# A change to a kernel

A Trainium2 kernel in raw Bass. Each change is traced through the code before it is run; then its result is given, and at the end why.

## The inputs

From the reference program:

~~~python
D_MODEL = 1024
BATCH = 1
SEQ = 512
DEPTH = 2
N_MIXERS = 2
CHUNK = 128
GMLP_WIDTH = D_MODEL
GMLP_GROUPS = 8
GMLP_GROUP_DIM = GMLP_WIDTH // GMLP_GROUPS
RWKV_HEAD = 64
RWKV_HEADS = D_MODEL // RWKV_HEAD
DECAY_LORA = 64
AAA_LORA = 64
MV_LORA = 32
GATE_LORA = 160
D_FF = 4 * D_MODEL
N_A = (DEPTH + 1) // 2
N_B = DEPTH // 2
N_VRES = max(N_B - 1, 0)
ALPHA = (2.0 * DEPTH) ** 0.25
BETA = (8.0 * DEPTH) ** -0.25
LN_EPS = 1e-5
GN_EPS = 64e-5
kernel_name = 'hybrid_gmlp_rwkv7_deepnorm_trunk'
~~~

The reference program's inputs, by name, type and shape:

~~~text
x: float32 [1, 512, 1024]
ln1_g: float32 [2, 1024]
ln1_b: float32 [2, 1024]
ln2_g: float32 [2, 1024]
ln2_b: float32 [2, 1024]
ffn_w1: float32 [2, 1024, 4096]
ffn_w2: float32 [2, 4096, 1024]
gm_w_in: float32 [1, 1024, 2048]
gm_vn_g: float32 [1, 1024]
gm_vn_b: float32 [1, 1024]
gm_ws: float32 [1, 8, 128, 128]
gm_bs: float32 [1, 8, 128]
gm_w_out: float32 [1, 1024, 1024]
rw_mu: float32 [1, 6, 1024]
rw_w_rkv: float32 [1, 3, 1024, 1024]
rw_w0: float32 [1, 1024]
rw_w1: float32 [1, 1024, 64]
rw_w2: float32 [1, 64, 1024]
rw_a0: float32 [1, 1024]
rw_a1: float32 [1, 1024, 64]
rw_a2: float32 [1, 64, 1024]
rw_g1: float32 [1, 1024, 160]
rw_g2: float32 [1, 160, 1024]
rw_k_k: float32 [1, 1024]
rw_k_a: float32 [1, 1024]
rw_r_k: float32 [1, 16, 64]
rw_gn_g: float32 [1, 1024]
rw_gn_b: float32 [1, 1024]
rw_w_o: float32 [1, 1024, 1024]
rw_v0: float32 [0, 1024]
rw_v1: float32 [0, 1024, 32]
rw_v2: float32 [0, 32, 1024]
~~~

## The kernel

This version passes the check below. Parts that the changes do not touch are left out, as marked.

~~~python
import math
from contextlib import ExitStack
import concourse.bass as bass
from concourse import mybir
P = 128
SLOTS = 4
LN_EPS = 1e-5
GN_EPS = 64e-5
BASE = 8
LEVELS = (8, 16, 32, 64)
ALU = mybir.AluOpType
ACT = mybir.ActivationFunctionType
# ... lines 13 to 17 left out
        self.sem, self.n = sem, 0
# ... lines 19 to 22 left out
class Step:
    def __init__(self, i, c):
        self.i, self.c, self.half = i, c, c % 2
        self.t = i + c // 2 if c >= 2 else i
    def nth(self, per_step, k):
        return self.i * (2 * per_step) + (self.c * per_step + k)
    def loaded(self):
        return self.i * 16 + (self.c // 2 + 1) * 16
def trunk(nc, x, ln1_g, ln1_b, ln2_g, ln2_b, ffn_w1, ffn_w2, gm_w_in, gm_vn_g, gm_vn_b, gm_ws, gm_bs,
          gm_w_out, rw_mu, rw_w_rkv, rw_w0, rw_w1, rw_w2, rw_a0, rw_a1, rw_a2, rw_g1, rw_g2, rw_k_k,
          rw_k_a, rw_r_k, rw_gn_g, rw_gn_b, rw_w_o, out):
    _, S, D = x.shape
    depth, _, FF = ffn_w1.shape
    GROUPS = gm_ws.shape[1]
    TT, KT, FT = S // P, D // P, FF // P
    ALPHA = (2.0 * depth) ** 0.25
    HALF = D // 2
    HEADS, N = rw_r_k.shape[1:]
    LORA, GLORA = rw_w1.shape[2], rw_g1.shape[2]
    HH = HEADS // 2
# ... lines 43 to 61 left out
    first_slab, first_act, at, act_at = {}, {}, 0, 0
    for name, kind, count, _ in stream:
        first_slab[name] = at
# ... lines 65 to 68 left out
    with ExitStack() as ctx:
        here = [(nc.sbuf_base + 31) // 32 * 32]
# ... lines 71 to 79 left out
        place = {}
        def sem(name):
            return ctx.enter_context(nc.semaphore(name))
        raw = sb("raw", [P, SLOTS, D])
        w_hi = sb("w_hi", [P, SLOTS, D], F32R)
        w_lo = sb("w_lo", [P, SLOTS, D], F32R)
        a_hi = sb("a_hi", [P, SLOTS, S], F32R)
        a_lo = sb("a_lo", [P, SLOTS, S], F32R)
        PAD = 8
        xT = sb("xT", [P, KT, PAD + S])
        x_tok = sb("x_tok", [P, TT, D])
        xT_hi = sb("xT_hi", [P, KT, S], F32R)
        xT_lo = sb("xT_lo", [P, KT, S], F32R)
# ... lines 93 to 106 left out
        cursor = [0, 0]
        def over(name, shape):
            size = 4
            for n in shape[1:]:
                size *= n
            where, cursor[0] = cursor[0], cursor[0] + (size + 31) // 32 * 32
            assert cursor[0] <= cursor[1], name
            return sb(name, shape, at=where)
        cursor[:] = place["big"] + (FT * S - 4 * D) * 4, place["gains"]
        k_k, k_a, r_k = (over(name, [P, D]) for name in ("k_k", "k_a", "r_k"))
# ... lines 117 to 120 left out
        keep_level = [over(f"keep_level{b}", [P, P]) for b in LEVELS]
# ... lines 122 to 140 left out
        early = over("early", [P, 2, 4, HALF])
        late = over("late", [P, 2, 2, HALF])
        SIG, AA, KK, RR = range(4)
        GG, VV = range(2)
        tok_ar = over("tok_ar", [P, 2, HALF])
# ... lines 146 to 166 stand in the diff
        gn = sb("gn", [P, 2, D], at=place["gains"])
        mu = sb("mu", [P, 6, KT])
        mu_rows = sb("mu_rows", [6 * KT, P])
        halves = sb("halves", [P, 2])
        select = sb("select", [P, BASE])
        decays = sb("decays", [P, 2, PAIRS, 2])
        small = sb("small", [P, 9, HH])
        SQ, NORM, RNORM, YSUM, YVAR, YSTD, YR, BONUS = range(8)
# ... lines 175 to 186 stand in the diff
        bank = [ctx.enter_context(nc.psum_tensor(f"bank{b}", [P, S], F32)) for b in range(8)]
        raw_in = [sem(f"raw_in{j}") for j in range(SLOTS)]
        w_hi_ready, w_lo_ready, slab_used = sem("w_hi_ready"), sem("w_lo_ready"), sem("slab_used")
        a_hi_ready, a_lo_ready = sem("a_hi_ready"), sem("a_lo_ready")
        tile_summed = sem("tile_summed")
        bank_read = sem("bank_read")
        squared = sem("squared")
        v_read = sem("v_read")
        x_in, gains_in, ws_arrived, bs_arrived = sem("x_in"), sem("gains_in"), sem("ws_arrived"), sem("bs_arrived")
        ident_ready, ws_masked, wsT_summed, wsT_ready = sem("ident_ready"), sem("ws_masked"), sem("wsT_summed"), sem("wsT_ready")
        x_turned, xT_ready, xT_split = sem("x_turned"), sem("xT_ready"), sem("xT_split")
# ... lines 198 to 202 left out
        lora_mixed, lora_used, lora_summed, low_ready = sem("lora_mixed"), sem("lora_used"), sem("lora_summed"), sem("low_ready")
        bank_projected, proj_read = sem("bank_projected"), sem("proj_read")
        stage_out = [sem("stage_out0"), sem("stage_out1")]
        x_mixed, ones_ready, masks_ready, state_zero = sem("x_mixed"), sem("ones_ready"), sem("masks_ready"), sem("state_zero")
        early_in, late_in = [sem("early_in0"), sem("early_in1")], [sem("late_in0"), sem("late_in1")]
        late_used = sem("late_used")
        cum_summed, lx_ready, exp_ready = sem("cum_summed"), sem("lx_ready"), sem("exp_ready")
        kk_scaled, kk_squared, ss_ready, norm_ready, k_ready = (
            sem("kk_scaled"), sem("kk_squared"), sem("ss_ready"), sem("norm_ready"), sem("k_ready"))
# ... lines 212 to 217 stand in the diff
        mu_in, mu_turned, mu_ready = sem("mu_in"), sem("mu_turned"), sem("mu_ready")
        y_summed, s_summed, state_ready = sem("y_summed"), sem("s_summed"), sem("state_ready")
        yc_ready, yq_ready, yvar_ready, ystd_ready, yr_ready, bonus_ready, y_done = (
            sem("yc_ready"), sem("yq_ready"), sem("yvar_ready"), sem("ystd_ready"), sem("yr_ready"),
            sem("bonus_ready"), sem("y_done"))
        prep_linked, end_linked, pool_linked, rk_scaled = (
            sem("prep_linked"), sem("end_linked"), sem("pool_linked"), sem("rk_scaled"))
        y_turned, yT_ready = sem("y_turned"), sem("yT_ready")
        STEPS = 2 * TT
# ... lines 227 to 234 left out
        def _(sp):
            sp.dma_start(x_tok[:], x[0].rearrange("(t p) n -> p t n", p=P)).then_inc(x_in, 16)
            def load(name, source, i, j):
                n0 = first_slab[name]
                if n0 + j >= SLOTS or not isinstance(i, int) or i > 0:
                    sp.wait_ge(w_lo_ready, i * SLOTS + (n0 + j - SLOTS + 1))
                dst = raw[:, j, :]
                if dict((s[0], s[1]) for s in stream)[name] == "columns":
                    dst = dst.rearrange("p (k c) -> p k c", c=P)
                sp.dma_start(dst, source(i * SLOTS + j)).then_inc(raw_in[j], 16)
            def load_early(t, half):
                sp.dma_start(early[:, half, :, :],
                             proj[0:4, t, :, half * HALF:(half + 1) * HALF].rearrange("u p n -> p u n")
                             ).then_inc(early_in[half], 16)
            def load_late(t, half):
                sp.dma_start(late[:, half, :, :],
                             proj[4:6, t, :, half * HALF:(half + 1) * HALF].rearrange("u p n -> p u n")
                             ).then_inc(late_in[half], 16)
            for name, _, count, source in stream:
# ... lines 254 to 260 stand in the diff
                                load_early(0, 1)
                                for z in range(2):
# ... lines 263 to 265 left out
                                with sp.Fori(1, TT) as t:
                                    for half in range(2):
                                        sp.wait_ge(bonus_ready, t * 2 + (half - 1))
# ... lines 269 to 281 left out
        def _(pool):
# ... lines 283 to 301 left out
            def then(instruction):
                pool.wait_ge(pool_done, done.inc(instruction))
            def keep(out, compare, pattern, base, by_partition):
                then(nc.gpsimd.affine_select(out=out, in_=out, compare_op=compare, fill=0.0, base=base,
                                             pattern=pattern, channel_multiplier=by_partition))
            then(nc.gpsimd.memset(keep_before[:], 1.0))
            keep(keep_before[:, 0, :], ALU.is_gt, [[1, P]], 0, -1)
            keep(keep_before[:, 1, :], ALU.is_ge, [[1, P]], 0, -1)
            then(nc.gpsimd.memset(keep_block[:], 1.0))
            blocks = keep_block[:].rearrange("p (m c) -> p m c", c=BASE)
            keep(blocks, ALU.is_ge, [[-BASE, P // BASE], [0, BASE]], 0, 1)
# ... lines 313 to 322 stand in the diff
            keep(cumulate[MID:P, :], ALU.is_ge, [[1, P]], -MID, -1)
            then(nc.gpsimd.memset(halves[:], 0.0))
            then(nc.gpsimd.memset(halves[0:MID, 0:1], DECAY))
            nc.gpsimd.memset(halves[MID:P, 1:2], DECAY).then_inc(masks_ready, 1)
            pool.wait_ge(masks_ready, 1)
# ... lines 328 to 333 stand in the diff
                pool.wait_ge(k_ready, n.nth(1, 1))
                nc.gpsimd.tensor_tensor(rk[:], early[:, half, RR, :], early[:, half, KK, :], ALU.mult
                                        ).then_inc(rk_scaled, 1)
                pool.wait_ge(rk_scaled, n.nth(1, 1))
                nc.gpsimd.tensor_tensor(rk[:], rk[:], r_k[:, col], ALU.mult).then_inc(rk_ready, 1)
            def finish(s):
                half, col = s.half, slice(s.half * HALF, (s.half + 1) * HALF)
                def link(k, instruction):
                    instruction.then_inc(pool_linked, 1)
                    pool.wait_ge(pool_linked, s.nth(5, k))
                def heads(ap):
                    return ap.rearrange("p (h n) -> p h n", n=N)
# ... lines 346 to 352 stand in the diff
                link(2, nc.gpsimd.tensor_tensor(heads(yc[:]), heads(yc[:]), per_head(YR), ALU.mult))
                link(3, nc.gpsimd.tensor_tensor(yc[:], yc[:], gn[:, 0, col], ALU.mult))
                link(4, nc.gpsimd.tensor_tensor(yc[:], yc[:], gn[:, 1, col], ALU.add))
                link(5, nc.gpsimd.tensor_tensor(yc[:], yc[:], bonus_v[:], ALU.add))
# ... lines 357 to 366 stand in the diff
            low_groups(first_slab["rw_out"] // SLOTS, SLABS // SLOTS)
        @block.scalar
        def _(act):
# ... lines 370 to 380 left out
            def round_weights(i, j, n0):
                n0, j = n0 + j // SLOTS * SLOTS, j % SLOTS
                act.wait_ge(raw_in[j], i * 16 + 16 * (n0 // SLOTS + 1))
                if not isinstance(i, int) or n0 + i * SLOTS >= SLOTS:
                    act.wait_ge(slab_used, i * SLOTS + (n0 + j - SLOTS + 1))
                nc.scalar.activation(w_hi[:, j, :], raw[:, j, :], ACT.Copy).then_inc(w_hi_ready, 1)
            AHEAD = 2
            def ahead(i, j, n0):
                if isinstance(i, int) and n0 + i * SLOTS + j + AHEAD >= SLABS:
                    return
                round_weights(i, j + AHEAD, n0)
            def row_product(name, count, source, wait_source=None):
                n0 = first_slab[name]
                def group(i, aheads):
                    for j in range(SLOTS):
                        if j < aheads:
                            ahead(i, j, n0)
                        if wait_source is not None:
                            wait_source(i * SLOTS + j)
                        nc.scalar.activation(a_hi[:, j, :], source(i * SLOTS + j), ACT.Copy).then_inc(a_hi_ready, 1)
                if count == KT:
                    group(0, SLOTS)
                else:
                    with act.Fori(0, count // SLOTS - 1) as i:
                        group(i, SLOTS)
                group(count // SLOTS - 1, AHEAD)
# ... lines 407 to 432 stand in the diff
            for t in range(TT):
                turned(0, t)
            for h in range(2):
                act.wait_ge(wsT_summed, h + 1)
                nc.scalar.activation(wsT[:, 4 * h:4 * h + 4, :], bank[6 + h][:].rearrange("p (g t) -> p g t", t=P),
                                     ACT.Copy).then_inc(wsT_ready, 1)
# ... lines 439 to 452 left out
            for f in range(KT):
                n0 = first_slab["u"]
                ahead(f // SLOTS, f % SLOTS, n0)
                if f in (1, 2, 3, 4):
                    std_of(0, f - 1)
                act.wait_ge(slab_used, n0 + f + 1)
# ... lines 459 to 465 stand in the diff
                                    (lg1[:], rw_g1[0].rearrange("(k p) n -> p k n", p=P)),
                                    (lw2[0:LORA, :], rw_w2[0]), (lw2[LORA:LORA + 1, :], rw_w0),
                                    (la2[0:LORA, :], rw_a2[0]), (la2[LORA:LORA + 1, :], rw_a0),
                                    (lg2[:], rw_g2[0, 0:P]), (lg2b[:], rw_g2[0, P:GLORA])):
# ... lines 470 to 484 stand in the diff
                row_product(f"down{layer}", FT, lambda k: big[:, k, :])
            load_gains(2, ln2_g[0:1], ln2_b[0:1])
            mlp(0, KT, loads_between=True)
# ... lines 488 to 525 left out
            for u, name in enumerate(products):
                n0 = first_slab[name]
# ... lines 528 to 544 left out
            def decays_of(n):
                act.wait_ge(lx_ready, n.nth(1, 1))
                nc.scalar.activation(decays[:, n.half], bank[5][:, 0:2 * PAIRS].rearrange("p (a b) -> p a b", b=2),
                                     ACT.Exp).then_inc(exp_ready, 1)
                nc.scalar.activation(p_prev[:], p_prev[:], ACT.Exp).then_inc(exp_ready, 1)
                nc.scalar.activation(p_inv[:], bank[4][:], ACT.Exp, scale=-1.0).then_inc(exp_ready, 1)
                nc.scalar.activation(p_mid[:], bank[4][:], ACT.Exp).then_inc(exp_ready, 1)
# ... lines 552 to 563 left out
            def iteration(q, s, n):
# ... lines 565 to 568 left out
                for z in range(STAGES):
                    if z in ON_ACT:
                        for g in range(2):
                            act.wait_ge(inv_summed, q.nth(2 * STAGES, 2 * z + g + 1))
                            nc.scalar.activation(inverse[q.half][z][3][:, 4 * g:4 * g + 4, :],
                                                 bank[2 * (z % 2) + g][:].rearrange("p (h t) -> p h t", t=P), ACT.Copy
                                                 ).then_inc(inv_copied, 1)
                    if s and z == 0:
                        copy_x(s)
# ... lines 578 to 588 stand in the diff
            decays_of(Step(0, 0))
# ... lines 590 to 597 left out
            act.wait_ge(late_used, STEPS)
            next_weights("value", KT)
            load_gains(3, ln1_g[1:2], ln1_b[1:2])
            for t in range(TT):
                for h in range(2):
                    act.wait_ge(y_turned, 2 * t + h + 1)
                    nc.scalar.activation(yT[:, 4 * h:4 * h + 4, t * P:(t + 1) * P],
                                         bank[2 * t + h][:].rearrange("p (k t) -> p k t", t=P), ACT.Copy
# ... lines 606 to 612 stand in the diff
        @block.vector
        def _(dve):
            done = Tally(dve_done)
            def then(instruction):
                dve.wait_ge(dve_done, done.inc(instruction))
# ... lines 618 to 647 left out
            def residual_norm(name, which, times, split=True):
                dve.wait_ge(gains_in, 32 * (which + 2))
                product = [s[0] for s in stream if s[1] == "rows"].index(name)
                for t in range(TT):
                    if t < TT - 1:
                        dve.wait_ge(tile_summed, product * (TT - 1) + t + 1)
                    else:
                        dve.wait_ge(slab_used, first_slab[name] + dict((s[0], s[2]) for s in stream)[name])
                    for h in range(2):
                        y = x_tok[:, t, h * HALF:(h + 1) * HALF]
                        last = done.inc(nc.vector.scalar_tensor_tensor(y, y, ALPHA, bank[2 * t + h][:],
                                                                       ALU.mult, ALU.add))
# ... lines 660 to 676 stand in the diff
            dve.wait_ge(gains_in, 32)
# ... lines 678 to 691 left out
            groups(KT, lambda i, j: low_of(i, j, first_act["gm_out"], lambda k: gatedT[:, k, :]))
            residual_norm("gm_out", 0, 1)
            def mlp(layer, up_before):
                def square(i, j):
                    dve.wait_ge(bank_read, i * SLOTS + (up_before + j + 1))
                    nc.vector.tensor_tensor(big[:, i * SLOTS + j, :], relu[:, j % 2, :], relu[:, j % 2, :],
                                            ALU.mult).then_inc(squared, 1)
                groups(FT, square)
                groups(FT, lambda i, j: low_of(i, j, first_act[f"down{layer}"], lambda k: big[:, k, :]))
# ... lines 701 to 733 left out
            def per_head(k):
# ... lines 735 to 741 stand in the diff
            def scale_kk(n):
                dve.wait_ge(early_in[n.half], n.loaded())
                nc.vector.tensor_tensor(kkn[:], early[:, n.half, KK, :], k_k[:, n.half * HALF:(n.half + 1) * HALF],
                                        ALU.mult).then_inc(kk_scaled, 1)
            def sum_kk(n):
                dve.wait_ge(kk_squared, n.nth(1, 1))
                nc.vector.tensor_reduce(small[:, SQ, :], by_head(scratch[:]), AX.X, ALU.add).then_inc(ss_ready, 1)
            def decay_before(n):
                dve.wait_ge(cum_summed, n.nth(1, 1))
                nc.vector.scalar_tensor_tensor(p_prev[:], early[:, n.half, SIG, :], -DECAY, bank[4][:],
                                               ALU.mult, ALU.add).then_inc(lx_ready, 1)
            def normalise_kk(n):
                dve.wait_ge(norm_ready, n.nth(1, 1))
# ... lines 755 to 769 stand in the diff
                nc.vector.tensor_tensor(tok_ar[:, A_, :], kkn[:], p_prev[:], ALU.mult).then_inc(tok_ready, 1)
                dve.wait_ge(exp_ready, n.nth(4, 3))
# ... lines 772 to 777 stand in the diff
            def sum_bonus(n):
                dve.wait_ge(rk_ready, n.nth(1, 1))
                nc.vector.tensor_reduce(small[:, BONUS + n.half, :], by_head(rk[:]), AX.X, ALU.add
                                        ).then_inc(bonus_ready, 1)
# ... lines 782 to 787 left out
            def state_behind(s):
                dve.wait_ge(s_summed, s.nth(1, 1))
                for e in range(2):
                    rows_, cols_ = slice(e * N, (e + 1) * N), slice(e * N, (e + 1) * N)
                    now = state[rows_, s.half, :, cols_]
# ... lines 793 to 798 left out
            def centre_y(s):
                dve.wait_ge(y_summed, s.nth(1, 1))
                end_link(s, 3, nc.vector.tensor_reduce(small[:, YSUM, :], by_head(bank[7][:]), AX.X, ALU.add))
                end_link(s, 4, nc.vector.tensor_scalar(small[:, YSUM, :], small[:, YSUM, :], 1.0 / N, None, ALU.mult))
                nc.vector.tensor_tensor(by_head(yc[:]), by_head(bank[7][:]), per_head(YSUM), ALU.subtract
                                        ).then_inc(yc_ready, 1)
# ... lines 805 to 812 left out
            def four_heads(mask):
                return mask[:].unsqueeze(1).broadcast_to([P, 4, P])
            def iteration(q, s, n):
# ... lines 816 to 823 left out
                def link(k, instruction):
                    instruction.then_inc(base_linked, 1)
                    dve.wait_ge(base_linked, q.nth(4 + 2 * (BASE - 1), k))
                for g in range(2):
                    four = slice(4 * g, 4 * g + 4)
# ... lines 829 to 848 left out
                for g in range(2):
                    four = slice(4 * g, 4 * g + 4)
                    nc.vector.tensor_tensor(
                        inv_t[:, q.half, four, :].rearrange("p h (m c) -> p h m c", c=BASE),
                        block_inv[:, four, :].unsqueeze(2).broadcast_to([P, 4, P // BASE, BASE]),
                        keep_block[:].rearrange("p (m c) -> p m c", c=BASE).unsqueeze(1).broadcast_to([P, 4, P // BASE, BASE]),
                        ALU.mult).then_inc(base_ready, 1)
                if s:
# ... lines 857 to 894 stand in the diff
            dve.wait_ge(slab_used, first_slab["rw_out"])
            then(nc.vector.memset(state[:], 0.0))
            then(nc.vector.memset(start[:], 0.0))
            then(nc.vector.tensor_reduce(select[:], ident[:].rearrange("p (m j) -> p j m", j=BASE), AX.X, ALU.add))
            for c in range(BASE):
                here = select[:, c:c + 1].broadcast_to([P, HH])
# ... lines 901 to 912 left out
            groups(KT, lambda i, j: low_of(i, j, first_act["rw_out"], lambda k: yT[:, k, :]))
# ... lines 914 to 917 left out
        def _(pe):
# ... lines 919 to 921 left out
            def row_tile(j, t, start, stop):
                tok = slice(t * P, (t + 1) * P)
                for a, ws in ((a_hi, (w_hi, w_lo)), (a_lo, (w_hi,))):
                    for w in ws:
                        for h in range(2):
                            last = nc.tensor.matmul(bank[2 * t + h][:], a[:, j, tok], w[:, j, h * HALF:(h + 1) * HALF],
# ... lines 928 to 934 stand in the diff
                    pe.wait_ge(w_lo_ready, i * SLOTS + (n0 + j + 1))
                    pe.wait_ge(a_hi_ready, i * SLOTS + (m0 + j + 1))
                    pe.wait_ge(a_lo_ready, i * SLOTS + (m0 + j + 1))
                def group(i, start):
                    for j in range(SLOTS):
                        arrived(i, j)
                        for t in range(TT):
                            if start and j == 0 and bank_free is not None:
                                bank_free(t)
                            last = row_tile(j, t, start and j == 0, False)
                        last.then_inc(slab_used, 1)
                group(0, True)
                if count > 2 * SLOTS:
                    with pe.Fori(1, count // SLOTS - 1) as i:
                        group(i, False)
                for t in range(TT):
                    for j in range(SLOTS):
                        if t == 0:
                            arrived(count // SLOTS - 1, j)
# ... lines 954 to 976 stand in the diff
                for h in range(2):
                    for k in range(4):
                        last = nc.tensor.transpose(bank[2 * t + h][:, k * P:(k + 1) * P],
                                                   x_tok[:, t, (4 * h + k) * P:(4 * h + k + 1) * P], ident[:])
                    last.then_inc(x_turned, 1)
# ... lines 982 to 986 left out
            for h in range(2):
                pe.wait_ge(xT_ready, 7 + h)
# ... lines 989 to 991 left out
            pe.wait_ge(xT_ready, 2 * TT)
            pe.wait_ge(mu_in, 16)
            nc.tensor.transpose(bank[5][:, 0:6 * KT], mu_rows[:], ident[0:6 * KT, 0:6 * KT]).then_inc(mu_turned, 1)
# ... lines 995 to 1001 stand in the diff
                else:
                    pe.wait_ge(bank_read, f - 3)
                column_slab(f // SLOTS, f % SLOTS, first_slab["u"])
            pe.wait_ge(v_ready, TT)
            for g in range(GROUPS):
# ... lines 1007 to 1010 left out
                                            wsT[:, g, :], start=True, stop=True)
# ... lines 1012 to 1030 stand in the diff
                for m, products in enumerate((((0, lw1[:, k, :]),), ((1, la1[:, k, :]),),
                                              ((2, lg1[:, k, 0:P]), (3, lg1[:, k, P:GLORA])))):
# ... lines 1033 to 1131 left out
            def iteration(q, s, n):
                interactions(q)
                for z, (what, left, right, _, _, next_to_last) in enumerate(inverse[q.half]):
                    for g in range(2):
                        if z == 0:
# ... lines 1137 to 1142 stand in the diff
                            evacuated(q, z - 2, g)
                        elif s:
                            pe.wait_ge(inv_added, q.nth(2 * len(ON_DVE), 0))
                        for h in range(4 * g, 4 * g + 4):
                            dst = bank[2 * (z % 2) + g][:, (h % 4) * P:(h % 4 + 1) * P]
# ... lines 1148 to 1175 left out
            for t in range(TT):
                pe.wait_ge(late_used, 2 * t + 2)
                for h in range(2):
                    for k in range(4):
                        last = nc.tensor.transpose(bank[2 * t + h][:, k * P:(k + 1) * P],
# ... lines 1181 to 1188 stand in the diff
def kernel(**inputs):
    import numpy as np
# ... lines 1191 to 1202 left out
~~~

## The check

Each version is built for the chip and then run in the instruction-level simulator with its race detector on. The run must end, and the outputs must be finite and agree with the reference within bounds. A version can fail by a data race, a semaphore race, a deadlock, NaN or inf, wrong values, a read of memory that it has not written, or a refusal by the build. The simulator fills memory that was never written with NaN and refuses most reads of bytes that still belong to an earlier tile. The race detector takes semaphore waits and drains, with what follows from them, as order. Queue order serves between TensorE's matmuls and transposes, except in the row-tile case below; on another engine it does not order a compute instruction's write after an earlier compute instruction's read, whatever the distance. It also counts as data races, when nothing orders them, two engines on one PSUM bank and 32-partition quadrant, reads included; two matmuls from different row tiles of one tiling mode into one bank and quadrant; and two Pool instructions in which different Q7 cores both read or both write the same 16 partitions, the cores being counted from each operand's start partition. A wait on an engine's compute instruction covers its earlier compute instructions. Most reads of SBUF or PSUM bytes last written under another tensor's name are refused, padding included.

## Change 1, to the kernel above

~~~diff
--- before.py
+++ after.py
@@ -146,21 +146,23 @@
         tok_bk = over("tok_bk", [P, 2, 2, HALF])
         A_, R_, B_, K_ = range(4)
         turned4 = over("turned4", [P, 2, PAIRS, 4, P])
-        kkn, p_mid, p_inv, p_prev, scratch, rk = (over(name, [P, HALF]) for name in
-                                                  ("kkn", "p_mid", "p_inv", "p_prev", "scratch", "rk"))
+        kkn, p_mid, p_inv, p_prev, scratch, k_gain = (over(name, [P, HALF]) for name in
+                                                  ("kkn", "p_mid", "p_inv", "p_prev", "scratch", "k_gain"))
         gram_t = over("gram_t", [P, HH, P])
         in_block = over("in_block", [P, HH, P])
         left_inv = over("left_inv", [P, HH, P])
         block_n = over("block_n", [P, HH, BASE])
         spread = over("spread", [P, BASE, HH, BASE])
-        cursor[:] = place["raw"] + 2 * D * 4, place["x_tok"]
+        cursor[:] = place["raw"] + D * 4, place["x_tok"]
         gram = over("gram", [P, 2, HH, 4, P])
         B_A, B_R, K_A, K_R = range(4)
         inv_t = over("inv_t", [P, 2, HH, P])
         inv = over("inv", [P, HH, P])
+        level_n = [over("level_n", [P, HH, P]), in_block]
         block_inv = over("block_inv", [P, HH, BASE])
         terms = over("terms", [P, HH, BASE, BASE])
         xs, us, yc, bonus_v = (over(name, [P, HALF]) for name in ("xs", "us", "yc", "bonus_v"))
+        rk = bonus_v
         start = over("start", [P, PAIRS, P])
         y_tok = over("y_tok", [P, TT, D])
         yT = sb("yT", [P, KT, S], at=place["big"])
@@ -175,12 +177,13 @@
         def inverse_of(half):
             growing = inv_t[:, half]
             stages = [("turn", gram[:, half, :, B_A, :], None, gram_t, "act", False)]
-            for _ in LEVELS:
-                stages += [("mask", gram_t, growing, left_inv, "dve", True), ("turn", growing, None, inv, "act", False),
+            for level in range(len(LEVELS)):
+                stages += [("left", level_n[level % 2], growing, left_inv, "act", True), ("turn", growing, None, inv, "act", False),
                            ("add", inv, left_inv, growing, "dve", True)]
             return stages
         inverse = [inverse_of(half) for half in range(2)]
         STAGES = len(inverse[0])
+        LEFT = [1 + 3 * level for level in range(len(LEVELS))]
         ON_ACT = [s for s in range(STAGES) if inverse[0][s][4] == "act"]
         ON_DVE = [s for s in range(STAGES) if inverse[0][s][4] == "dve"]
         proj = nc.dram_tensor("proj", (6, TT, P, D), F32, kind="Internal").ap()
@@ -212,6 +215,7 @@
         tok_ready, rk_ready, turned_summed, turned_ready = sem("tok_ready"), sem("rk_ready"), sem("turned_summed"), sem("turned_ready")
         gram_summed, gram_ready, base_ready = sem("gram_summed"), sem("gram_ready"), sem("base_ready")
         spread_ready, replicated, base_linked = sem("spread_ready"), sem("replicated"), sem("base_linked")
+        level_ready, k_linked = sem("level_ready"), sem("k_linked")
         inv_summed, inv_copied, inv_added = sem("inv_summed"), sem("inv_copied"), sem("inv_added")
         start_ready, x_summed, xs_ready, u_summed, us_ready = (
             sem("start_ready"), sem("x_summed"), sem("xs_ready"), sem("u_summed"), sem("us_ready"))
@@ -254,7 +258,7 @@
                 if count == KT:
                     for i in range(count // SLOTS):
                         for j in range(SLOTS):
-                            if (name, i, j) == ("rw_out", 0, 2):
+                            if (name, i, j) == ("rw_out", 0, 1):
                                 for z in range(2):
                                     sp.wait_ge(stage_out[z], 16 * 5 * TT // 2)
                                 load_early(0, 0)
@@ -313,10 +317,10 @@
             keep(blocks, ALU.is_ge, [[BASE, P // BASE], [0, BASE]], BASE - 1, -1)
             for b, level in zip(LEVELS, keep_level):
                 then(nc.gpsimd.memset(level[:], 0.0))
-                odd = level[:].rearrange("p (m e c) -> p m e c", e=2, c=b)[:, :, 1, :]
-                then(nc.gpsimd.memset(odd, 1.0))
-                keep(odd, ALU.is_ge, [[-2 * b, P // (2 * b)], [0, b]], 0, 1)
-                keep(odd, ALU.is_ge, [[2 * b, P // (2 * b)], [0, b]], b - 1, -1)
+                even = level[:].rearrange("p (m e c) -> p m e c", e=2, c=b)[:, :, 0, :]
+                then(nc.gpsimd.memset(even, 1.0))
+                keep(even, ALU.is_ge, [[-2 * b, P // (2 * b)], [0, b]], -b, 1)
+                keep(even, ALU.is_ge, [[2 * b, P // (2 * b)], [0, b]], 2 * b - 1, -1)
             then(nc.gpsimd.memset(cumulate[0:MID, :], -DECAY))
             then(nc.gpsimd.memset(cumulate[MID:P, :], DECAY))
             keep(cumulate[0:MID, :], ALU.is_gt, [[-1, P]], 0, 1)
@@ -328,6 +332,29 @@
             low_groups(first_slab["key"] // SLOTS, first_slab["rw_out"] // SLOTS)
             pool.wait_ge(gn_in, 32)
             pool.wait_ge(rw_in, 48)
+            def level_of(q, level):
+                if level == 0:
+                    pool.wait_ge(base_linked, q.nth(4 + 2 * (BASE - 1), 4))
+                for g in range(2):
+                    four = slice(4 * g, 4 * g + 4)
+                    if level == 0:
+                        pool.wait_ge(inv_copied, q.nth(2 * len(ON_ACT), g + 1))
+                    elif level >= 2:
+                        pool.wait_ge(inv_summed, q.nth(2 * STAGES, 2 * LEFT[level - 2] + g + 1))
+                    nc.gpsimd.tensor_tensor(level_n[level % 2][:, four, :], gram_t[:, four, :],
+                                            keep_level[level][:].unsqueeze(1).broadcast_to([P, 4, P]), ALU.mult
+                                            ).then_inc(level_ready, 1)
+            def scale_k(n):
+                now, gain = early[:, n.half], k_a[:, n.half * HALF:(n.half + 1) * HALF]
+                def link(k, instruction):
+                    instruction.then_inc(k_linked, 1)
+                    pool.wait_ge(k_linked, n.nth(3, k))
+                pool.wait_ge(early_in[n.half], n.loaded())
+                link(1, nc.gpsimd.tensor_tensor(k_gain[:], now[:, AA, :], gain, ALU.mult))
+                link(2, nc.gpsimd.tensor_tensor(k_gain[:], k_gain[:], gain, ALU.subtract))
+                pool.wait_ge(kk_scaled, n.nth(1, 1))
+                link(3, nc.gpsimd.tensor_tensor(k_gain[:], k_gain[:], now[:, KK, :], ALU.mult))
+                nc.gpsimd.tensor_tensor(now[:, KK, :], now[:, KK, :], k_gain[:], ALU.add).then_inc(k_ready, 1)
             def bonus_terms(n):
                 half, col = n.half, slice(n.half * HALF, (n.half + 1) * HALF)
                 pool.wait_ge(early_in[half], n.loaded())
@@ -346,7 +373,7 @@
                 def per_head(k):
                     return small[:, k, :].unsqueeze(2).broadcast_to([P, HH, N])
                 pool.wait_ge(late_in[half], s.loaded())
-                pool.wait_ge(bonus_ready, s.nth(1, 1))
+                pool.wait_ge(bonus_ready, s.nth(1, 2 if s.c < STEPS - 1 else 1))
                 link(1, nc.gpsimd.tensor_tensor(heads(bonus_v[:]), heads(late[:, half, VV, :]),
                                                 per_head(BONUS + half), ALU.mult))
                 pool.wait_ge(yr_ready, s.nth(1, 1))
@@ -357,10 +384,19 @@
                 nc.gpsimd.tensor_tensor(y_tok[:, s.t, col], yc[:], late[:, half, GG, :], ALU.mult
                                         ).then_inc(late_used, 1)
             def iteration(q, s, n):
+                level_of(q, 0)
+                level_of(q, 1)
+                if n:
+                    scale_k(n)
+                level_of(q, 2)
+                level_of(q, 3)
                 if s:
                     finish(s)
                 if n:
                     bonus_terms(n)
+            pool.wait_ge(a_lo_ready, first_act["value"] + KT)
+            scale_k(Step(0, 0))
+            pool.wait_ge(slab_used, first_slab["rw_out"])
             bonus_terms(Step(0, 0))
             steps(pool, iteration)
             finish(Step(0, STEPS - 1))
@@ -407,26 +443,31 @@
             def next_weights(name, count):
                 for j in range(AHEAD, SLOTS):
                     ahead(count // SLOTS - 1, j, first_slab[name])
-            def turned(times, t):
+            def turned(times, t, rounded=False):
                 for h in range(2):
                     b = 2 * t + h
                     act.wait_ge(x_turned, times * 2 * TT + b + 1)
-                    nc.scalar.activation(xT[:, 4 * h:4 * h + 4, PAD + t * P:PAD + (t + 1) * P],
-                                         bank[b][:].rearrange("p (k t) -> p k t", t=P), ACT.Copy
+                    dst = (xT_hi[:, 4 * h:4 * h + 4, t * P:(t + 1) * P] if rounded
+                           else xT[:, 4 * h:4 * h + 4, PAD + t * P:PAD + (t + 1) * P])
+                    nc.scalar.activation(dst, bank[b][:].rearrange("p (k t) -> p k t", t=P), ACT.Copy
                                          ).then_inc(xT_ready, 1)
             def std_of(norm, t):
                 act.wait_ge(var_ready, norm * TT + t + 1)
                 nc.scalar.activation(std[:], mean_var[:, 1:2], ACT.Sqrt).then_inc(std_ready, 1)
-            def finish_norm(name, count, norm, times):
+            def finish_norm(name, count, norm, times, rounded=False):
                 for t in range(TT):
                     if t == TT - 1:
                         next_weights(name, count)
                     std_of(norm, t)
                     if times is not None and t == 2:
-                        turned(times, 0)
+                        turned(times, 0, rounded)
+                        turned(times, 1, rounded)
+                if rounded:
+                    for j in range(SLOTS - AHEAD, SLOTS):
+                        round_weights(count // SLOTS, j, first_slab[name])
                 if times is not None:
-                    for t in range(1, TT):
-                        turned(times, t)
+                    for t in range(2, TT):
+                        turned(times, t, rounded)
             load_gains(0, gm_vn_g, gm_vn_b)
             round_weights(0, 0, 0)
             round_weights(0, 1, 0)
@@ -459,7 +500,7 @@
                 nc.scalar.activation(uT[:, f, :], bank[f % SLOTS][:], ACT.Gelu).then_inc(bank_read, 1)
             load_gains(1, ln1_g[0:1], ln1_b[0:1])
             row_product("gm_out", KT, lambda k: gatedT[:, k, :], lambda k: act.wait_ge(gated, 2 * k + 2))
-            finish_norm("gm_out", KT, 1, 1)
+            finish_norm("gm_out", KT, 1, 1, True)
             def load_small():
                 for dst, source in ((lw1[:], rw_w1[0].rearrange("(k p) n -> p k n", p=P)),
                                     (la1[:], rw_a1[0].rearrange("(k p) n -> p k n", p=P)),
@@ -470,15 +511,18 @@
                     nc.scalar.dma_start(dst, source).then_inc(lora_in, 16)
             def mlp(layer, up_before, loads_between=False):
                 n0 = first_slab[f"up{layer}"]
-                def up_body(i, j):
-                    ahead(i, j, n0)
+                def up_body(i, j, further=True):
                     act.wait_ge(slab_used, i * SLOTS + (n0 + j + 1))
                     if layer or not (isinstance(i, int) and i == 0 and j < 2):
                         act.wait_ge(squared, i * SLOTS + (FT * layer + j + 1))
                     nc.scalar.activation(relu[:, j % 2, :], bank[j][:], ACT.Relu).then_inc(bank_read, 1)
-                with act.Fori(0, FT // SLOTS) as i:
+                    if further:
+                        round_weights(i, j + SLOTS, n0)
+                with act.Fori(0, FT // SLOTS - 1) as i:
                     for j in range(SLOTS):
                         up_body(i, j)
+                for j in range(SLOTS):
+                    up_body(FT // SLOTS - 1, j, j < AHEAD)
                 act.wait_ge(squared, FT * (layer + 1) + 2)
                 if loads_between:
                     load_small()
@@ -578,11 +622,11 @@
                         copy_u(s)
                     if n and z == 0:
                         square_kk(n)
-                    if n and z == 2:
-                        decays_of(n)
-                    if s and z == 5:
+                    if s and z == 2:
                         square_y(s)
                     if n and z == 5:
+                        decays_of(n)
+                    if n and z == 8:
                         norm_of(n)
                     if s and z == 8:
                         std_y(s)
@@ -606,7 +650,7 @@
                                          ).then_inc(yT_ready, 1)
             act.wait_ge(yT_ready, 2 * TT)
             row_product("rw_out", KT, lambda k: yT[:, k, :])
-            finish_norm("rw_out", KT, 3, 3)
+            finish_norm("rw_out", KT, 3, 3, True)
             load_gains(4, ln2_g[1:2], ln2_b[1:2])
             mlp(1, KT + FT)
             finish_norm("down1", FT, 4, None)
@@ -660,17 +704,28 @@
                     dve.wait_ge(dve_done, last)
                     normalise(x_tok[:, t, :], (which + 1) * TT + t, x_ready)
                     if t == 2 and times is not None and split:
-                        split_x(0, times)
+                        low_x(0, times)
+                        low_x(1, times)
                 if times is not None and split:
-                    for t in range(1, TT):
-                        split_x(t, times)
+                    for t in range(2, TT):
+                        low_x(t, times)
+            def low_x(t, times):
+                for h in range(2):
+                    k = slice(4 * h, 4 * h + 4)
+                    dve.wait_ge(xT_ready, times * 2 * TT + 2 * t + h + 1)
+                    nc.vector.tensor_tensor(xT_lo[:, k, t * P:(t + 1) * P],
+                                            bank[2 * t + h][:].rearrange("p (k t) -> p k t", t=P),
+                                            xT_hi[:, k, t * P:(t + 1) * P].bitcast(F32), ALU.subtract
+                                            ).then_inc(xT_split, 1)
             def split_x(t, times):
                 dve.wait_ge(xT_ready, times * 2 * TT + 2 * (t + 1))
                 here = slice(t * P, (t + 1) * P)
                 src = xT[:, :, PAD + t * P:PAD + (t + 1) * P]
                 then(nc.vector.tensor_copy(xT_hi[:, :, here], src))
-                nc.vector.tensor_tensor(xT_lo[:, :, here], src, xT_hi[:, :, here].bitcast(F32), ALU.subtract
-                                        ).then_inc(xT_split, 1)
+                for h in range(2):
+                    k = slice(4 * h, 4 * h + 4)
+                    nc.vector.tensor_tensor(xT_lo[:, k, here], src[:, k, :], xT_hi[:, k, here].bitcast(F32),
+                                            ALU.subtract).then_inc(xT_split, 1)
             for t in range(TT):
                 split_x(t, 0)
             groups(KT, lambda i, j: low_of(i, j, first_act["v"], lambda k: xT[:, k, PAD:]))
@@ -735,7 +790,7 @@
                 return small[:, k, :].unsqueeze(2).broadcast_to([P, HH, N])
             def prep_link(n, k, instruction):
                 instruction.then_inc(prep_linked, 1)
-                dve.wait_ge(prep_linked, n.nth(5, k))
+                dve.wait_ge(prep_linked, n.nth(4, k))
             def end_link(s, k, instruction):
                 instruction.then_inc(end_linked, 1)
                 dve.wait_ge(end_linked, s.nth(5, k))
@@ -755,15 +810,8 @@
                 prep_link(n, 1, nc.vector.tensor_scalar(small[:, NORM, :], small[:, NORM, :], 1e-12, None, ALU.max))
                 prep_link(n, 2, nc.vector.reciprocal(small[:, RNORM, :], small[:, NORM, :]))
                 prep_link(n, 3, nc.vector.tensor_tensor(by_head(kkn[:]), by_head(kkn[:]), per_head(RNORM), ALU.mult))
-            def scale_k(n):
-                now = early[:, n.half]
-                prep_link(n, 4, nc.vector.scalar_tensor_tensor(scratch[:], now[:, AA, :], -1.0,
-                                                               k_a[:, n.half * HALF:(n.half + 1) * HALF],
-                                                               ALU.add, ALU.mult))
-                nc.vector.scalar_tensor_tensor(now[:, KK, :], scratch[:], 1.0, now[:, KK, :],
-                                               ALU.add, ALU.mult).then_inc(k_ready, 1)
-                dve.wait_ge(k_ready, n.nth(1, 1))
-                prep_link(n, 5, nc.vector.scalar_tensor_tensor(scratch[:], kkn[:], -1.0, now[:, AA, :],
+            def scale_b(n):
+                prep_link(n, 4, nc.vector.scalar_tensor_tensor(scratch[:], kkn[:], -1.0, early[:, n.half, AA, :],
                                                                ALU.mult, ALU.mult))
             def decay_ab(n):
                 dve.wait_ge(exp_ready, n.nth(4, 2))
@@ -772,6 +820,8 @@
                 nc.vector.tensor_tensor(tok_bk[:, n.half, 0, :], scratch[:], p_inv[:], ALU.mult).then_inc(tok_ready, 1)
             def decay_kr(n):
                 now = early[:, n.half]
+                dve.wait_ge(k_ready, n.nth(1, 1))
+                dve.wait_ge(exp_ready, n.nth(4, 3))
                 nc.vector.tensor_tensor(tok_bk[:, n.half, 1, :], now[:, KK, :], p_inv[:], ALU.mult).then_inc(tok_ready, 1)
                 dve.wait_ge(exp_ready, n.nth(4, 4))
                 nc.vector.tensor_tensor(tok_ar[:, R_, :], now[:, RR, :], p_mid[:], ALU.mult).then_inc(tok_ready, 1)
@@ -857,38 +907,35 @@
                     state_behind(s)
                 if n:
                     decay_before(n)
+                if s:
+                    centre_y(s)
+                if n:
+                    sum_kk(n)
                 for g in range(2):
                     dve.wait_ge(base_ready, q.nth(2, g + 1))
                 for z in ON_DVE:
-                    what, _, _, result, _, _ = inverse[q.half][z]
+                    result = inverse[q.half][z][3]
                     for g in range(2):
                         dve.wait_ge(inv_summed, q.nth(2 * STAGES, 2 * z + g + 1))
                         four = slice(4 * g, 4 * g + 4)
                         product = bank[2 * (z % 2) + g][:].rearrange("p (h t) -> p h t", t=P)
-                        other = four_heads(keep_level[(z - 1) // 3]) if what == "mask" else result[:, four, :]
-                        nc.vector.tensor_tensor(result[:, four, :], product, other,
-                                                ALU.mult if what == "mask" else ALU.add).then_inc(inv_added, 1)
-                    if s and z == 1:
-                        centre_y(s)
-                    if n and z == 3:
-                        sum_kk(n)
-                    if s and z == 6:
+                        nc.vector.tensor_tensor(result[:, four, :], product, result[:, four, :], ALU.add
+                                                ).then_inc(inv_added, 1)
+                    if s and z == 3:
                         variance_y(s)
                     if n and z == 6:
+                        decay_kr(n)
+                    if n and z == 9:
                         normalise_kk(n)
-                    if n and z == 7:
-                        scale_k(n)
+                        scale_b(n)
+                        decay_ab(n)
                     if s and z == 9:
                         rstd_y(s)
-                    if n and z == 9:
-                        decay_ab(n)
-                    if n and z == 10:
-                        decay_kr(n)
             first_step, last_step = Step(0, 0), Step(0, STEPS - 1)
             scale_kk(first_step)
             sum_kk(first_step)
             normalise_kk(first_step)
-            scale_k(first_step)
+            scale_b(first_step)
             decay_before(first_step)
             decay_ab(first_step)
             decay_kr(first_step)
@@ -928,7 +975,7 @@
                                                     start=start and a is a_hi and w is w_hi,
                                                     stop=stop and a is a_lo)
                 return last
-            def row_product(name, count, turning=None, bank_free=None):
+            def row_product(name, count, turning=None, bank_free=None, split_turns=False):
                 n0, m0 = first_slab[name], first_act[name]
                 def arrived(i, j):
                     pe.wait_ge(w_hi_ready, i * SLOTS + (n0 + j + 1))
@@ -954,23 +1001,27 @@
                         last = row_tile(j, t, False, j == SLOTS - 1)
                         if t == TT - 1:
                             last.then_inc(slab_used, 1)
+                            if turning is not None and j == 1:
+                                turn_x(turning, 1)
                     if t < TT - 1:
                         last.then_inc(tile_summed, 1)
-                    if turning is not None and t >= 2:
-                        turn_x(turning, t - 2)
-                if turning is not None:
+                    if turning is not None and t == 2:
+                        turn_x(turning, 0)
+                if turning is not None and not split_turns:
                     for t in range(2, TT):
                         turn_x(turning, t)
-            def column_slab(i, j, n0):
+            def column_slab(i, j, n0, tokens=slice(0, S), used=True):
                 pe.wait_ge(w_hi_ready, i * SLOTS + (n0 + j + 1))
                 pe.wait_ge(w_lo_ready, i * SLOTS + (n0 + j + 1))
                 for k in range(KT):
                     col = slice(k * P, (k + 1) * P)
-                    nc.tensor.matmul(bank[j][:], w_hi[:, j, col], xT_hi[:, k, :], start=k == 0, stop=False)
-                    nc.tensor.matmul(bank[j][:], w_hi[:, j, col], xT_lo[:, k, :], start=False, stop=False)
-                    last = nc.tensor.matmul(bank[j][:], w_lo[:, j, col], xT_hi[:, k, :], start=False,
+                    dst = bank[j][:, tokens]
+                    nc.tensor.matmul(dst, w_hi[:, j, col], xT_hi[:, k, tokens], start=k == 0, stop=False)
+                    nc.tensor.matmul(dst, w_hi[:, j, col], xT_lo[:, k, tokens], start=False, stop=False)
+                    last = nc.tensor.matmul(dst, w_lo[:, j, col], xT_hi[:, k, tokens], start=False,
                                             stop=k == KT - 1)
-                last.then_inc(slab_used, 1)
+                if used:
+                    last.then_inc(slab_used, 1)
             def turn_x(norms, t):
                 if norms is not None:
                     pe.wait_ge(x_ready, norms * TT + t + 1)
@@ -995,7 +1046,7 @@
             pe.wait_ge(wsT_ready, 2)
             pe.wait_ge(mu_ready, 1)
             row_product("v", KT)
-            pe.wait_ge(xT_split, TT)
+            pe.wait_ge(xT_split, 2 * TT)
             for f in range(KT):
                 if f < 4:
                     pe.wait_ge(v_read, f + 1)
@@ -1012,19 +1063,24 @@
                 last.then_inc(mixed, 1)
             pe.wait_ge(bank_read, KT)
             pe.wait_ge(gated, 2 * GROUPS)
-            row_product("gm_out", KT, 0)
-            def mlp(layer, splits, up_before, turning):
+            row_product("gm_out", KT, 0, split_turns=True)
+            def mlp(layer, norms, splits, up_before, turning):
                 n0 = first_slab[f"up{layer}"]
-                pe.wait_ge(xT_split, splits)
+                pe.wait_ge(xT_split, splits + TT)
                 for f in range(SLOTS):
-                    column_slab(0, f, n0)
+                    column_slab(0, f, n0, slice(0, 2 * P), False)
+                    if f >= 2:
+                        turn_x(norms, f)
+                pe.wait_ge(xT_split, splits + 2 * TT)
+                for f in range(SLOTS):
+                    column_slab(0, f, n0, slice(2 * P, S))
                 with pe.Fori(1, FT // SLOTS) as i:
                     for j in range(SLOTS):
                         pe.wait_ge(bank_read, i * SLOTS + (up_before + j - SLOTS + 1))
                         column_slab(i, j, n0)
                 pe.wait_ge(bank_read, up_before + FT)
                 row_product(f"down{layer}", FT, turning)
-            mlp(0, 2 * TT, KT, 1)
+            mlp(0, 0, 2 * TT, KT, 1)
             pe.wait_ge(xT_ready, 3 * 2 * TT)
             pe.wait_ge(lora_in, 16 * 9)
             for k in range(KT):
@@ -1137,6 +1193,8 @@
                             pe.wait_ge(gram_ready, q.nth(HH, 4 * g + 4))
                         elif z == 1:
                             pe.wait_ge(base_ready, q.nth(2, 2))
+                        if z in LEFT:
+                            pe.wait_ge(level_ready, q.nth(2 * len(LEVELS), 2 * LEFT.index(z) + g + 1))
                         if next_to_last:
                             evacuated(q, z - 1, g)
                         if z >= 2:
@@ -1181,8 +1239,8 @@
                                                    y_tok[:, t, (4 * h + k) * P:(4 * h + k + 1) * P], ident[:])
                     last.then_inc(y_turned, 1)
             pe.wait_ge(yT_ready, 2 * TT)
-            row_product("rw_out", KT, 2)
-            mlp(1, 3 * TT, KT + FT, None)
+            row_product("rw_out", KT, 2, split_turns=True)
+            mlp(1, 2, 4 * TT, KT + FT, None)
 _INS = ["x", "ln1_g", "ln1_b", "ln2_g", "ln2_b", "ffn_w1", "ffn_w2", "gm_w_in", "gm_vn_g", "gm_vn_b", "gm_ws",
         "gm_bs", "gm_w_out", "rw_mu", "rw_w_rkv", "rw_w0", "rw_w1", "rw_w2", "rw_a0", "rw_a1", "rw_a2", "rw_g1",
         "rw_g2", "rw_k_k", "rw_k_a", "rw_r_k", "rw_gn_g", "rw_gn_b", "rw_w_o"]
~~~

### Trace

1. Hunks in order.
 - Tensors: `rk` gives its place to `k_gain` and becomes an alias of `bonus_v`; `gram` starts at `raw + D*4`; `level_n = [new, in_block]`.
 - Stages: "mask" (DVE) becomes "left" (ACT). New semaphores are `level_ready` and `k_linked`.
 - SP starts the early loads at rw_out slab 1.
 - Pool: level masks select even columns; `level_of` and `scale_k` are added; `finish` waits for one more `bonus_ready`.
 - ACT: `turned` can write `xT_hi` directly; more weights are rounded ahead; `up_body` is peeled; the z hooks move.
 - DVE: `low_x`, a two-part `split_x`, `scale_b`, moved hooks.
 - PE: turns are moved, up-slab 0..3 runs in two token halves, and `level_ready` waits appear.

2. Space. `level_n[0]` is 8*128*4 = 4096 bytes, and the start moves down by D*4 = 4096. `gram` is raw+4K..36K, `inv_t` ..44K, `inv` ..48K, `level_n[0]` ..52K, so `block_inv` and later names keep their addresses. `k_gain` has the size of the old `rk`. No growth.

3. Does raw slot 1 clash? SP now loads only rw_out slab 0 (raw[0]) before the scan. Does ACT round slab 1 before the scan and hang? `act.wait_ge(late_used, STEPS)` precedes `next_weights("value", KT)`, which rounds rw_out slabs 0 and 1, so that is after the scan. Raw slots 1 to 3 now cover 12K of `gram` half 0; half 1 begins at 20K, outside raw. SP's closing waits before that load are left out.

4. Mask algebra. Old: the product was kept where row i is in an even block and column j in the odd block of the same pair. `growing` is block diagonal of width b, so the sum over k runs only over j's odd block. New: `-2b*m + p - b >= 0` and `2b*m + 2b-1 - p >= 0` keep `gram_t` partitions in the odd block and columns in the even one. For b=8, m=0: p 8..15, columns 0..7. The product is the same.

5. Stage dependencies. ON_ACT is 0,1,2,4,5,7,8,10,11 (9); ON_DVE is 3,6,9,12; LEFT is 1,4,7,10. Stage 3 reads `inv` (stage 2) and `left_inv` (stage 1): the z-1 wait and the z-2 wait cover both. ACT rewrites `left_inv` at stage 4 after `inv_summed` of stage 4, behind PE's stage 3 read. The body of `evacuated` is left out.

6. Level buffers. Level 2 group 0 waits `inv_summed` 2*1+1 = 3, stage 1 group 0 summed, so heads 0..3 of `level_n[0]` are free. Level 3 waits for stage 4 likewise. Next iteration's level 0 waits `inv_copied` of its stage 0, which follows PE's stage 7 and 10 reads. `gram_t` is rewritten by ACT after PE's next stage 0, which follows PE's `level_ready` wait for level 3, hence Pool's reads. `in_block`: level 0 waits for four of 18 `base_linked` links; the group loop that makes them is left out, but 4 + 2*7 fits two links per group. DVE rewrites it after waiting for stage 12.

7. `rk` on `bonus_v`. In iteration q, `rk` holds q's terms and `finish(s)` overwrites them. `s.nth(1, 2)` is s+2, the sum of q. For the last finish, c = 7 takes 1, total 8. `bonus_terms(n)` follows link 5, which was waited for. In iteration 0 there is no `finish`; does the write of step 1's `rk` race DVE's read of step 0? The old order came through a DVE `k_ready`, which is now Pool's. `level_of(0, 2)` waits for PE stage 1, which waits `base_ready` from DVE. That covers the read if `sum_bonus(q)` stands early in DVE's iteration; its call is not in the printed tail, so it stands in the unprinted head.

8. `scale_k`. (a*ka - ka)*k + k equals the old value. `kk_scaled` guards DVE's read of the old KK; links wait each step; `bonus_terms` waits `k_ready` before `k_gain` can be rewritten. `rw_in` 48 covers `k_a`. All operands are SBUF fp32, legal on Pool. For step 0, `a_lo_ready` and `early_in` are reachable without `slab_used` at `first_slab["rw_out"]`, and DVE's `decay_kr(first_step)` waits only for that, so no cycle.

9. Hooks. DVE z=6 `decay_kr` waits `exp_ready` 4 from ACT z=5; ACT stage 5 needs only DVE's stage 3. Pool reaches `scale_k(n)` after levels 0 and 1. `normalise_kk` at z=9 needs ACT z=8. `centre_y` before the loop needs `y_summed`; PE needs nothing from DVE's adds until stage 4. `p_inv` and `p_mid` are rewritten after `lx_ready`, behind DVE's earlier reads. `yc` is rewritten after the wait for `rk_ready` of q, which follows the earlier `finish`. The order of `tok_ready` changes in the loop to K, R, A, B; PE's waits on it are left out, and only a wait for all four is indifferent.

10. x turning. Counts: initial `xT_split` 8; gm_out makes 16; rw_out makes 24. `mlp(0,0,8)` waits 12 then 16; `mlp(1,2,16)` waits 20 then 24. At 12, `low_x(0)` and `low_x(1)` have read banks 0..3, so column slabs may overwrite them. Turns 2 and 3 go to banks 4..7 after `x_ready`, which follows the residual reads. The second half's `start` clears written bits in the bank but leaves data, as the Trainium skill's PSUM page says; columns 0..255 are complete, so nothing is lost.

11. Is `xT` still needed? It is skipped only for gm_out and rw_out, whose visible consumers are the up products on `xT_hi`/`xT_lo`. down0 still writes it.

12. Weights. After gm_out, slabs 0,1 come from `next_weights`; i=2, j=2,3 wait `slab_used` n0+7 and n0+8, which the finished product supplies. These precede `turned(2)`, so PE has slab 2 before the turn. `up_body` rounds slab j+4 after `slab_used` n0+j+1, the exact release. In the peeled last group j=0,1 round down slabs 0,1, and `row_product` resumes at 2.

13. ACT at t=2 waits for `turned(1)`; PE turns tile 1 during tile 3, needing only `x_ready` 2. DVE then does tile 3. No cycle.

14. No fault follows from the printed lines. The riskiest new access is Pool's `rk` write over `bonus_v`, closed by the wait for `s.nth(1, 2)` and, in iteration 0, by the `inv_summed` wait. The residual risk is a race through the reordered `tok_ready` or an unprinted `xT_split` wait. The forecast is a pass.

Verdict before the run: it passes the check (chance of passing: 75 in 100).

### Result

The version passed the check.

## Why change 1 passed

A near version deadlocked:

~~~text
DeadlockException: Deadlock detected!
simulate(): machine quiescent with 14 timeline(s) still parked — deadlock:
  Core 0: ACT waits for PE, PE waits for ACT.
  The program has branches, so an instruction said to be still to come may never run.
  Core 0: ACT is stuck at I-1103 (Activation, kernel.py:452): x_turned (Sem121) is 12 and must be >= 13. PE I-4567 (Matmult, kernel.py:1024) would add 1, but comes 28 instructions after I-4538, where PE is stuck; 19 more instructions would add to it.
  Core 0: PE is stuck at I-45
~~~

From that version to this one:

~~~diff
--- before.py
+++ after.py
@@ -463,4 +463,7 @@
                         turned(times, 0, rounded)
                         turned(times, 1, rounded)
+                if rounded:
+                    for j in range(SLOTS - AHEAD, SLOTS):
+                        round_weights(count // SLOTS, j, first_slab[name])
                 if times is not None:
                     for t in range(2, TT):
@@ -509,13 +512,16 @@
             def mlp(layer, up_before, loads_between=False):
                 n0 = first_slab[f"up{layer}"]
-                def up_body(i, j):
-                    ahead(i, j, n0)
+                def up_body(i, j, further=True):
                     act.wait_ge(slab_used, i * SLOTS + (n0 + j + 1))
                     if layer or not (isinstance(i, int) and i == 0 and j < 2):
                         act.wait_ge(squared, i * SLOTS + (FT * layer + j + 1))
                     nc.scalar.activation(relu[:, j % 2, :], bank[j][:], ACT.Relu).then_inc(bank_read, 1)
-                with act.Fori(0, FT // SLOTS) as i:
+                    if further:
+                        round_weights(i, j + SLOTS, n0)
+                with act.Fori(0, FT // SLOTS - 1) as i:
                     for j in range(SLOTS):
                         up_body(i, j)
+                for j in range(SLOTS):
+                    up_body(FT // SLOTS - 1, j, j < AHEAD)
                 act.wait_ge(squared, FT * (layer + 1) + 2)
                 if loads_between:
~~~

The easiest place to break was the new order on PE in `mlp`. It runs `column_slab(0, f, n0, slice(0, 2 * P), False)` and calls `turn_x(norms, f)` only after f = 2 and f = 3. So tile 2's turn stands behind PE's waits for the third up slab. These first passes add nothing to `slab_used`, and the second passes need tile 3 as well, so all four slabs must be rounded first.

`finish_norm` has `next_weights` round slabs 0 and 1. The added `round_weights(count // SLOTS, j, first_slab[name])` rounds 2 and 3 before `turned(2)`. Its waits, `slab_used` n0+7 and n0+8, are met by the eight slabs of the product just finished.

The near version left slab 2 to `ahead` in `up_body`, behind the turns. Its message fits: `x_turned` is 12 (8 + 4) and ACT needs 13, the first half of tile 2. PE is likely parked on slab 2's weight wait; the message is cut off there.

The second hunk keeps the count: `round_weights(i, j + SLOTS, n0)` waits for n0+j+1, already waited for in the body, and the peeled group stops at `j < AHEAD`, down slabs 0 and 1. The rule, that a producer must not queue behind a wait its consumer can meet only afterwards, comes from the code and the message.

The trace in hindsight. The forecast was right. Step 12 decided it: it placed slabs 2 and 3 before `turned(2)`, "so PE has slab 2 before the turn", and its n0+7, n0+8 and n0+j+1 recount correctly.

Two steps overstate. Step 8: "waits only for that"; `decay_kr` also waits for `exp_ready` 3 and 4, which ACT's `decays_of(Step(0, 0))` gives. Step 9: "needs only DVE's stage 3"; PE's stage 4 stands before it and also waits for Pool's `level_ready`. Neither makes a cycle.

Steps 3, 5, 6, 7 and 9 rested partly on left-out lines: SP's closing waits, `evacuated`, the `base_linked` loop, the place of `sum_bonus` and PE's `tok_ready` waits. The pass settles these doubts for the simulator; the chip was not run.

To carry over. When a change puts one engine's work for another behind slabs that the other engine must round, list both queues in order and check that every slab needed before the hand-over is rounded ahead of the wait for it, then recount the prefetch distance up to the last group.
